# A change to a kernel

A Trainium2 kernel in Tile. Each change is traced through the code before it is run; then its result is given, and at the end why.

## The inputs

From the reference program:

~~~python
D_MODEL = 1024
BATCH = 1
SEQ = 1024
DEPTH = 1
GLA_HEADS = 4
GLA_DK = 64
GLA_DV = 128
GLA_RANK = 16
GLA_TAU = 16.0
GLA_CHUNK = 64
SGU_GROUPS = 4
SGU_DC = 128
SGU_CHUNK = 128
D_FF = 4 * D_MODEL
EPS = 1e-6
GLA_QK = GLA_HEADS * GLA_DK
GLA_V = GLA_HEADS * GLA_DV
SGU_W = SGU_GROUPS * SGU_DC
D_MIX = GLA_V + SGU_W
IN_SIZES = (GLA_QK, GLA_QK, GLA_V, GLA_V, GLA_RANK, GLA_RANK, SGU_W, SGU_W)
D_IN = GLA_QK * 2 + GLA_V * 2 + GLA_RANK * 2 + SGU_W * 2
SPLIT_POINTS = (GLA_QK, 2 * GLA_QK, 2 * GLA_QK + GLA_V, 2 * GLA_QK + 2 * GLA_V,
                2 * GLA_QK + 2 * GLA_V + GLA_RANK, 2 * GLA_QK + 2 * GLA_V + 2 * GLA_RANK,
                2 * GLA_QK + 2 * GLA_V + 2 * GLA_RANK + SGU_W)
_first_inputs = first_inputs
_narrow_inputs = first_inputs
D_MIX_2 = 2 * D_MODEL
D_SSM = D_MIX_2 // 2
SSM_HEAD_DIM = 64
SSM_HEADS = D_SSM // SSM_HEAD_DIM
SSM_GROUPS = 2
SSM_HEADS_PER_GROUP = SSM_HEADS // SSM_GROUPS
D_STATE = 128
D_CONV = 5
CHUNK = 128
def setup_inputs(seed=0):
    out = dict(first_inputs(seed))
    for name, value in second_inputs(seed + 1).items():
        if name != "x":
            out[name + "_2"] = value
    for name, value in third_inputs(seed + 2).items():
        if name != "x":
            out[name + "_3"] = value
    return out
def setup_inputs(seed=0):
    import zlib
    import numpy as np
    out = dict(_drawn_inputs(seed))
    spreads = {}
    factors = {}
    for name, (base, spread) in spreads.items():
        noise = np.random.default_rng([zlib.crc32(name.encode()), seed]).standard_normal(out[name].shape)
        drawn = base * np.exp(spread * noise) if base else spread * noise
        out[name] = __import__('jax').numpy.asarray(drawn.astype(out[name].dtype))
    for name, factor in factors.items():
        out[name] = (out[name] * factor).astype(out[name].dtype)
    return out
~~~

## The kernel

This version passes the check below. Parts that the changes do not touch are left out, as marked.

~~~python
import math
from contextlib import ExitStack
import numpy as np
import concourse.bass as bass
import concourse.tile as tile
from concourse import mybir
from concourse._compat import with_exitstack
from concourse.masks import make_identity
F32 = mybir.dt.float32
F32R = mybir.dt.float32r
BF16 = mybir.dt.bfloat16
U8 = mybir.dt.uint8
I32 = mybir.dt.int32
AF = mybir.ActivationFunctionType
OP = mybir.AluOpType
AX = mybir.AxisListType
PSUM = bass.MemoryType.PSUM
DRAM = bass.MemoryType.DRAM
S = 1024
NT = 8
ROW_BUFS = 34
PCOLS = {}
_n = 0
for _name, _w in (
    ("nm", 8), ("ba", 4), ("glag", 4), ("sgug", 4), ("nmlp", 8),
    ("leg", 8), ("leb", 8), ("cw2", 60), ("cb2", 12), ("subln", 1),
    ("ln3", 8), ("cw3", 248), ("cb3", 8), ("cng", 8), ("cnb", 8), ("bpw", 8), ("lb", 16),
    ("on", 8), ("peg", 8),
):
    PCOLS[_name] = (_n, _w)
    _n += _w
NPCOL = _n
class Kern:
    def __init__(self, ctx, tc, a):
        self.tc, self.nc, self.a = tc, tc.nc, a
        nc = self.nc
        e = ctx.enter_context
        self.cst = e(tc.tile_pool(name="cst", bufs=1))
        self.big = e(tc.tile_pool(name="big", bufs=2))
        self.rows = e(tc.tile_pool(name="rows", bufs=ROW_BUFS))
        self.sm = e(tc.tile_pool(name="sm", bufs=2))
        self.ps = e(tc.tile_pool(name="ps", bufs=2, space=PSUM))
        self.dr = e(tc.tile_pool(name="dr", bufs=1, space=DRAM))
        c = self.cst
        self.pv = c.tile([128, NPCOL], F32, name="pv")
        nc.sync.dma_start(self.pv, a["params"])
        self.ident = c.tile([128, 128], F32, name="ident")
        make_identity(nc, self.ident)
    def row(self, dt=F32, name="r", shape=(128, 1024)):
        return self.rows.tile(list(shape), dt, name=name, tag="row")
    def mm(self, shape=(128, 1024)):
        return self.ps.tile(list(shape), F32, name="mm", tag="mm")
    def tp(self, shape=(128, 4, 128)):
        return self.ps.tile(list(shape), F32, name="tp", tag="tp")
    def ax(self, shape=(128, 4, 128)):
        return self.ps.tile(list(shape), F32, name="ax", tag="ax")
    def small(self, shape, name, dt=F32, bufs=2):
        return self.sm.tile(list(shape), dt, name=name, tag=name, bufs=bufs)
    def p(self, name, i=0, n=1):
        o, w = PCOLS[name]
        return self.pv[:, o + i:o + i + n]
    def dram(self, name, shape, dt=F32):
        return self.dr.tile(list(shape), dt, name=name, tag=name)
    def bcast_row(self, name, n, off=0, dst=None):
        src = self.a[name]
        if dst is None:
            dst = self.row(name="bc_" + name)[:, :n]
        self.nc.sync.dma_start(dst, bass.AP(tensor=src.tensor, offset=src.offset + off, ap=[[0, 128], [1, n]]))
        return dst
    def weights(self, src, shape):
        nc = self.nc
        raw = self.big.tile([128, 2048], F32, name="wraw", tag="wraw")
        nc.sync.dma_start(raw, src)
        hi = self.big.tile([128, 2048], F32R, name="whi", tag="whi")
        lo = self.big.tile([128, 2048], F32R, name="wlo", tag="wlo")
        for s in (slice(0, 1024), slice(1024, 2048)):
            nc.scalar.copy(hi[:, s], raw[:, s])
            nc.vector.tensor_sub(lo[:, s], raw[:, s], hi[:, s].bitcast(F32))
        v = lambda t: t.rearrange("p (k c) -> p k c", k=shape[0])
        return v(hi), v(lo)
    def mm3(self, out, lhs, rhs, first=True, last=True):
        t = self.nc.tensor
        t.matmul(out, lhs[0], rhs[0], start=first, stop=False)
        t.matmul(out, lhs[0], rhs[1], start=False, stop=False)
        t.matmul(out, lhs[1], rhs[0], start=False, stop=last)
    def proj_t(self, w, j, hT, m=128):
        out = self.mm((m, 1024))
        nk = len(hT)
        for h in range(2):
            for k in range(nk):
                s = slice(h * 512, h * 512 + 512)
                c = slice(j * m, j * m + m)
                self.mm3(out[:, s], (w[0][:, k, c], w[1][:, k, c]), (hT[k][0][:, s], hT[k][1][:, s]),
                         k == 0, k == nk - 1)
        return out
    def proj_n(self, w, hT, toks, n):
        out = self.mm((128, len(toks), n))
        nk = len(hT)
        for i, t in enumerate(toks):
            s = slice(t * 128, t * 128 + 128)
            for k in range(nk):
                self.mm3(out[:, i], (hT[k][0][:, s], hT[k][1][:, s]), (w[0][:, k], w[1][:, k]),
                         k == 0, k == nk - 1)
        return out
    def split(self, src, name="h"):
        hi, lo = self.row(F32R, name + "h"), self.row(F32R, name + "l")
        self.nc.scalar.copy(hi, src)
        self.nc.vector.tensor_sub(lo, src, hi.bitcast(F32))
        return hi, lo
    def rsqrt(self, ssq, shape, scale, eps, name="rs"):
        nc = self.nc
        if len(shape) > 2:
            r = self.row(name=name, shape=[128, 3] + shape[1:])
            v, y, t = r[:, 0], r[:, 1], r[:, 2]
        else:
            v, y, t = (self.small(shape, name + x) for x in "vyt")
        nc.vector.tensor_scalar(v, ssq, scale, eps, op0=OP.mult, op1=OP.add)
        nc.vector.tensor_scalar(y.bitcast(I32), v.bitcast(I32), 1, None, op0=OP.logical_shift_right)
        nc.vector.tensor_scalar(y.bitcast(I32), y.bitcast(I32), -1, 0x5F3759DF, op0=OP.mult, op1=OP.add)
        nc.vector.tensor_scalar(v, v, -0.5, None, op0=OP.mult)
        for _ in range(3):
            nc.vector.tensor_mul(t, y, y)
            nc.vector.tensor_mul(t, t, v)
            nc.vector.scalar_tensor_tensor(y, t, 1.5, y, op0=OP.add, op1=OP.mult)
        return y
    def norm_t(self, X, g, eps, b=None, ln=False, keep=None):
        nc = self.nc
        hT = [(self.row(F32R, "hTh"), self.row(F32R, "hTl")) for _ in range(8)]
        for half in range(2):
            xn = []
            rs = None
            if not ln:
                ssq = self.small([128, 4], "ssq")
                for i in range(4):
                    j = self.row(BF16, "junk")
                    nc.scalar.activation(j, X[half * 4 + i], AF.Square, accum_out=ssq[:, i:i + 1])
                rs = self.rsqrt(ssq, [128, 4], 1.0 / 1024, eps)
            else:
                mv = self.small([128, 4, 2], "mv")
                for i in range(4):
                    st = self.small([128, 2, 6], "bst")
                    for s in range(2):
                        nc.vector.bn_stats(st[:, s], X[half * 4 + i][:, s * 512:s * 512 + 512])
                    nc.vector.bn_aggr(mv[:, i], st)
                rs = self.rsqrt(mv[:, :, 1], [128, 4], 1.0, eps)
            for i in range(4):
                x = X[half * 4 + i]
                y = self.row(name="xn")
                if ln:
                    nc.vector.tensor_scalar(y, x, mv[:, i, 0:1], rs[:, i:i + 1], op0=OP.subtract, op1=OP.mult)
                else:
                    nc.vector.tensor_scalar(y, x, rs[:, i:i + 1], None, op0=OP.mult)
                xn.append(y)
                if keep is not None:
                    keep(half * 4 + i, y)
            for k in range(8):
                p = self.tp()
                for i in range(4):
                    nc.tensor.transpose(p[:, i], xn[i][:, k * 128:k * 128 + 128], self.ident)
                s = slice(half * 512, half * 512 + 512)
                hi, lo = hT[k][0][:, s], hT[k][1][:, s]
                pf = p.rearrange("p a b -> p (a b)")
                gc = self.p(g, k)
                if b is None:
                    nc.scalar.activation(hi, pf, AF.Copy, scale=gc)
                    nc.vector.scalar_tensor_tensor(lo, pf, gc, hi.bitcast(F32), op0=OP.mult, op1=OP.subtract)
                else:
                    f = self.row(name="lnf", shape=(128, 512))
                    nc.scalar.activation(f, pf, AF.Identity, bias=self.p(b, k), scale=gc)
                    nc.scalar.copy(hi, f)
                    nc.vector.tensor_sub(lo, f, hi.bitcast(F32))
        return hT
    def load_rows(self, src):
        X = []
        for t in range(8):
            r = self.row(name="X")
            self.nc.sync.dma_start(r, src[t * 128:t * 128 + 128])
            X.append(r)
        return X
    def out_add(self, X, mixT, wname, g0):
        nc = self.nc
        for g in range(len(mixT) // 4):
            for c in range(2):
                w = self.weights(self.a[wname][g0 + g, c], (4, 512))
                for tpair in range(4):
                    t0 = tpair * 2
                    p = self.proj_n(w, mixT[g * 4:g * 4 + 4], (t0, t0 + 1), 512)
                    for i in range(2):
                        x = X[t0 + i][:, c * 512:c * 512 + 512]
                        nc.vector.tensor_add(x, p[:, i], x)
    def gate2(self, p, out):
        t = self.row(name="gt")
        self.nc.scalar.activation(t, p, AF.Tanh, scale=0.5)
        self.nc.vector.scalar_tensor_tensor(out, t, 1.0, p, op0=OP.add, op1=OP.mult)
def block(f):
    def g(K, X):
        with K.tc.tile_pool(name=f.__name__, bufs=1) as K.blk:
            return f(K, X)
    return g
@block
def block1(K, X):
    nc, a = K.nc, K.a
    hT = K.norm_t(X, "nm", 1e-6)
    mixd = K.dram("mixd1", [8, 128, 1024])
    gated = K.dram("gated1", [4, 128, 1024])
    wsT = K.blk.tile([128, 4, 128], F32, name="wsT")
    nc.sync.dma_start(wsT, a["wsT"])
    bsB = K.blk.tile([128, 4, 128], F32, name="bsB")
# ... lines 209 to 220 left out
        ssq = K.small([128, 8], "ssq8")
        nc.vector.tensor_reduce(ssq, sq, axis=AX.X, op=OP.add)
        rs = K.rsqrt(ssq, [128, 8], 1.0 / 128, 1e-6, "rs8")
# ... lines 224 to 232 left out
    for g in range(4):
        mx = K.row(name="sgu")
        for h in range(2):
            p = K.ax()
            for i in range(4):
                t = h * 4 + i
                nc.tensor.matmul(p[:, i], sv[t // 2][:, t % 2, g * 128:g * 128 + 128], wsT[:, g], start=True, stop=True)
            o = mx[:, h * 512:h * 512 + 512]
            nc.vector.scalar_tensor_tensor(o.rearrange("p (a b) -> p a b", a=4), p, K.p("sgug", g),
                                           bsB[:, g:g + 1].to_broadcast([128, 4, 128]), op0=OP.mult, op1=OP.add)
        nc.gpsimd.tensor_mul(mx, mx, su[g])
        nc.sync.dma_start(mixd[4 + g], mx)
    for g in range(2):
        w = K.weights(a["w_in1"][4 + g], (8, 256))
        for j in range(2):
            p = K.proj_t(w, j, hT)
            r = K.row(name="g1")
            K.gate2(p, r)
            nc.sync.dma_start(gated[2 * g + j], r)
    waf = K.row(name="waf", shape=(128, 8, 32))
    nc.sync.dma_start(waf, a["w_a1"])
    wah, wal = (K.row(F32R, n, (128, 8, 32)) for n in ("wah", "wal"))
    nc.scalar.copy(wah, waf)
    nc.vector.tensor_sub(wal, waf, wah.bitcast(F32))
    p = K.proj_t((wah, wal), 0, hT, 32)
    aT = K.row(name="aT")
    nc.scalar.copy(aT[:32], p)
    w2 = K.blk.tile([32, 4, 128], F32, name="w2a")
    nc.gpsimd.memset(w2, 0.0)
    nc.sync.dma_start(w2[0:16, :, 0:64], a["w_a2f"])
    nc.sync.dma_start(w2[16:32, :, 64:128], a["w_a2b"])
    scm = K.blk.tile([128, 1024], BF16, name="scm")
    nc.gpsimd.memset(scm, 1.0)
    scm3 = scm.rearrange("p (n c) -> p n c", c=64)
    nc.gpsimd.memset(scm3[0:64, :, 0:1], 0.0)
    nc.gpsimd.memset(scm3[64:128, :, 63:64], 0.0)
    C = []
    E1, M1 = [], []
    for h in range(4):
        p = K.mm()
        for s in range(2):
            nc.tensor.matmul(p[:, s * 512:s * 512 + 512], w2[:, h], aT[:32, s * 512:s * 512 + 512], start=True, stop=True)
        e, m = K.row(name="le"), K.row(name="lm")
        nc.scalar.activation(e, p, AF.Abs, bias=K.p("ba", h))
        nc.vector.tensor_scalar(m, p, K.p("ba", h), 0.0, op0=OP.add, op1=OP.min)
        nc.scalar.activation(e, e, AF.Exp, scale=-1.0)
        E1.append(e)
        M1.append(m)
    for h in range(4):
        e, m = E1[h], M1[h]
        nc.scalar.activation(e, e, AF.Ln, bias=1.0)
        nc.vector.tensor_sub(m, m, e)
        c = K.row(name="cum")
        nc.vector.tensor_tensor_scan(c[0:64], scm[0:64], m[0:64], 0.0, op0=OP.mult, op1=OP.add)
        nc.vector.tensor_tensor_scan(c[64:128, ::-1], scm[64:128, ::-1], m[64:128, ::-1], 0.0, op0=OP.mult, op1=OP.add)
        C.append(c)
    KD = [K.row(name="kd") for _ in range(4)]
    QD = [K.row(name="qd") for _ in range(4)]
    for dst, gi, sc in ((KD, 6, 1.0), (QD, 7, 0.125)):
        w = K.weights(a["w_in1"][gi], (8, 256))
        for j in range(2):
            p = K.proj_t(w, j, hT)
            for hh in range(2):
                src = p[64 * hh:64 * hh + 64]
                nc.scalar.activation(dst[2 * j + hh][0:64], src, AF.Copy, scale=sc)
                nc.vector.tensor_scalar(dst[2 * j + hh][64:128], src, sc, None, op0=OP.mult)
    V = [K.row(name="v", shape=(128, 2, 512)) for _ in range(4)]
    for g in range(2):
        w = K.weights(a["w_in1"][8 + g], (8, 256))
        for q in range(2):
            p = K.proj_n(w, hT, range(q * 4, q * 4 + 4), 256)
            for i in range(2):
                nc.scalar.copy(V[q * 2 + i][:, :, g * 256:g * 256 + 256], p[:, 2 * i:2 * i + 2])
    vt = lambda t, h: V[t // 2][:, t % 2, h * 128:h * 128 + 128]
    jp = K.row(name="jp", shape=(128, 128))
    nc.gpsimd.iota(jp, pattern=[[1, 128]], base=0, channel_multiplier=-1, allow_small_or_imprecise_dtypes=True)
    mk = K.blk.tile([128, 2, 128], U8, name="mk1")
    nc.vector.tensor_scalar(mk[:, 0], jp, 0.0, None, op0=OP.is_ge)
    nc.vector.tensor_scalar(mk[:, 1], jp, 0.0, None, op0=OP.is_lt)
    nc.vector.memset(mk[0:64, 0, 64:128], 0)
    nc.vector.memset(mk[64:128, 1, 0:64], 0)
    hg = K.small([128, 4], "hglag", bufs=1)
    nc.vector.tensor_scalar(hg, K.p("glag", 0, 4), 0.5, None, op0=OP.mult)
    for h in range(4):
        c = C[h]
        c3 = c.rearrange("p (n c) -> p n c", c=64)
        cm, cl, dec = (K.small([128, 16], n) for n in ("cm", "cl", "dec"))
        nc.vector.tensor_copy(cm[0:64], c3[0:64, :, 32])
        nc.vector.tensor_copy(cm[64:128], c3[64:128, :, 31])
        nc.vector.tensor_copy(cl[0:64], c3[0:64, :, 63])
        nc.vector.tensor_copy(cl[64:128], c3[64:128, :, 0])
        nc.scalar.activation(dec, cl, AF.Exp, scale=1.0 / 16)
        v3 = lambda t: t.rearrange("p (n c) -> p n c", c=64)
        d, dl = K.row(name="d"), K.row(name="dl")
        nc.vector.tensor_tensor(v3(d), c3, cm[:, :, None].to_broadcast([128, 16, 64]), op=OP.subtract)
        nc.gpsimd.tensor_tensor(v3(dl), c3, cl[:, :, None].to_broadcast([128, 16, 64]), op=OP.subtract)
        qi, ki, qb, kl = (K.row(name=n) for n in ("qi", "ki", "qb", "kl"))
        nc.scalar.activation(qi, d, AF.Exp, scale=1.0 / 16)
        nc.vector.tensor_mul(qi, qi, QD[h])
        nc.scalar.activation(ki, d, AF.Exp, scale=-1.0 / 16)
        nc.vector.tensor_mul(ki, ki, KD[h])
        nc.scalar.activation(qb, c, AF.Exp, scale=1.0 / 16)
        nc.gpsimd.tensor_mul(qb, qb, QD[h])
        nc.scalar.activation(kl, dl, AF.Exp, scale=-1.0 / 16)
        nc.vector.tensor_mul(kl, kl, KD[h])
        AT = K.row(name="AT", shape=(128, 8, 128))
        nc.gpsimd.memset(AT, 0.0)
        for half in range(2):
            for dr in range(2):
                p = K.ax()
                for i in range(4):
                    s = slice((half * 4 + i) * 128, (half * 4 + i) * 128 + 128)
                    pr = slice(64 * dr, 64 * dr + 64)
                    nc.tensor.matmul(p[:, i], ki[pr, s], qi[pr, s], start=True, stop=True)
                nc.vector.copy_predicated(AT[:, half * 4:half * 4 + 4], mk[:, dr:dr + 1].to_broadcast([128, 4, 128]), p)
        kn = K.row(name="kn", shape=(128, 8, 128))
        for half in range(2):
            p = K.tp()
            for i in range(4):
                t = half * 4 + i
                nc.tensor.transpose(p[:, i], kl[:, t * 128:t * 128 + 128], K.ident)
            nc.scalar.copy(kn[:, half * 4:half * 4 + 4], p)
        kv = [K.row(name="kv", shape=(128, 8, 128)) for _ in range(2)]
        for q in range(2):
            for u in range(2):
                p = K.ax()
                pr = slice(64 * u, 64 * u + 64)
                for i in range(4):
                    t = q * 4 + i
                    nc.tensor.matmul(p[:, i], kn[pr, t], vt(t, h)[pr], start=True, stop=True)
                nc.scalar.copy(kv[q][:, u::2], p)
        Si = [K.row(name="Si", shape=(128, 8, 128)) for _ in range(2)]
        at = lambda L, n: L[n // 8][:, n % 8]
        nc.gpsimd.memset(at(Si, 0)[0:64], 0.0)
        nc.gpsimd.memset(at(Si, 15)[64:128], 0.0)
        for n in range(15):
            f, b = slice(0, 64), slice(64, 128)
            m = 15 - n
            nc.vector.scalar_tensor_tensor(at(Si, n + 1)[f], at(Si, n)[f], dec[f, n:n + 1], at(kv, n)[f], op0=OP.mult, op1=OP.add)
            nc.vector.scalar_tensor_tensor(at(Si, m - 1)[b], at(Si, m)[b], dec[b, m:m + 1], at(kv, m)[b], op0=OP.mult, op1=OP.add)
        on = K.row(name="on", shape=(128, 8, 128))
        for half in range(2):
            p = K.ax()
            for i in range(4):
                t = half * 4 + i
                nc.tensor.matmul(p[:, i], AT[:, t], vt(t, h), start=True, stop=False, skip_group_check=True)
                for u in range(2):
                    n = 2 * t + u
                    nc.tensor.matmul(p[64 * u:64 * u + 64, i], qb[:, n * 64:n * 64 + 64], at(Si, n), start=False, stop=True, skip_group_check=True)
            nc.scalar.copy(on[:, half * 4:half * 4 + 4], p)
        sq = K.row(name="osq", shape=(128, 8, 128))
        nc.gpsimd.tensor_mul(sq, on, on)
        ssq = K.small([128, 8], "ssq8")
        nc.vector.tensor_reduce(ssq, sq, axis=AX.X, op=OP.add)
        rs = K.rsqrt(ssq, [128, 8], 1.0 / 128, 1e-6, "rs8")
        nc.vector.tensor_tensor(on, on, rs[:, :, None].to_broadcast([128, 8, 128]), op=OP.mult)
        gt = K.row(name="gl")
        nc.sync.dma_start(gt, gated[h])
        mx = K.row(name="mxg")
        for half in range(2):
            p = K.tp()
            for i in range(4):
                nc.tensor.transpose(p[:, i], on[:, half * 4 + i], K.ident)
            s = slice(half * 512, half * 512 + 512)
            nc.vector.scalar_tensor_tensor(mx[:, s], p.rearrange("p a b -> p (a b)"), hg[:, h:h + 1], gt[:, s], op0=OP.mult, op1=OP.mult)
        nc.sync.dma_start(mixd[h], mx)
    X = K.load_rows(a["x"])
    for part in (1, 0):
        mixT = []
        for k in range(4):
            r = K.row(name="mixr")
            nc.sync.dma_start(r, mixd[part * 4 + k])
            mixT.append(K.split(r, "mx"))
        K.out_add(X, mixT, "w_out1", part)
    K.dbg("x_mix", X)
    hT = K.norm_t(X, "nmlp", 1e-6)
    for g in range(8):
        h1 = []
        for u in range(2):
            w = K.weights(a["w_mlp1"][2 * g + u], (8, 256))
            for j in range(2):
                p = K.proj_t(w, j, hT)
                r, s = K.row(name="mr"), K.row(name="ms")
                hi, lo = K.row(F32R, "m1h"), K.row(F32R, "m1l")
                nc.scalar.activation(r, p, AF.Relu)
                nc.vector.scalar_tensor_tensor(s, p, 0.0, r, op0=OP.max, op1=OP.mult)
                nc.scalar.activation(hi, r, AF.Square)
                nc.vector.tensor_sub(lo, s, hi.bitcast(F32))
                h1.append((hi, lo))
        K.out_add(X, h1, "w_mlp2", g)
    K.dbg("x_mlp", X)
    gB = K.bcast_row("final_norm_g", 1024)
    for half in range(2):
        ssq = K.small([128, 4], "ssq")
        for i in range(4):
            j = K.row(BF16, "junk")
            nc.scalar.activation(j, X[half * 4 + i], AF.Square, accum_out=ssq[:, i:i + 1])
        rs = K.rsqrt(ssq, [128, 4], 1.0 / 1024, 1e-6)
        for i in range(4):
            x = X[half * 4 + i]
            nc.vector.scalar_tensor_tensor(x, x, rs[:, i:i + 1], gB, op0=OP.mult, op1=OP.mult)
    return X
ALPHA = 2.0 ** 0.25
LAM_INIT = 0.8 - 0.6 * math.exp(0.0)
def ln_rows(K, X, g, b, eps):
    nc = K.nc
    for half in range(2):
        mv = K.small([128, 4, 2], "mv")
        for i in range(4):
            st = K.small([128, 2, 6], "bst")
            for s in range(2):
                nc.vector.bn_stats(st[:, s], X[half * 4 + i][:, s * 512:s * 512 + 512])
            nc.vector.bn_aggr(mv[:, i], st)
        rs = K.rsqrt(mv[:, :, 1], [128, 4], 1.0, eps)
        for i in range(4):
            x = X[half * 4 + i]
            nc.vector.tensor_scalar(x, x, mv[:, i, 0:1], rs[:, i:i + 1], op0=OP.subtract, op1=OP.mult)
            nc.gpsimd.tensor_mul(x, x, g)
            nc.vector.tensor_add(x, x, b)
def quad_rsqrt(K, sq, ones, scale, eps):
    p = K.ax((128, 2, 128))
    for hf in range(2):
        for j in range(4):
            t = hf * 4 + j
            K.nc.tensor.matmul(p[32 * j:32 * j + 32, hf], ones[:, 0:32], sq[:, t * 128:t * 128 + 128], start=True, stop=True)
    return K.rsqrt(p, [128, 2, 128], scale, eps, "rsq")
def spread(K, rs, x, out):
    for hf in range(2):
        p = K.tp()
        for j in range(4):
            K.nc.tensor.matmul(p[:, j], K.ident[:, 32 * j:32 * j + 1].to_broadcast([128, 128]), rs[:, hf], start=True, stop=True)
        s = slice(hf * 512, hf * 512 + 512)
        K.nc.vector.tensor_tensor(out[:, s], p.rearrange("p a b -> p (a b)"), x[:, s], op=OP.mult)
@block
def block2(K, X):
# ... lines 468 to 471 left out
    nc.gpsimd.tensor_scalar(bA, bA, ALPHA, None, op0=OP.mult)
    def keep(t, y):
        nc.gpsimd.tensor_mul(X[t], y, gA)
        nc.gpsimd.tensor_add(X[t], X[t], bA)
        nc.sync.dma_start(hd[t], X[t])
    hT = K.norm_t(X, "leg", 1e-5, b="leb", ln=True, keep=keep)
    xd = K.dram("xd", [8, 128, 1024])
    cwh = K.blk.tile([128, 72], F32, name="cwh")
# ... lines 480 to 482 left out
    BN = [K.row(name="BN", shape=(128, 4, 2, 128)) for _ in range(2)]
# ... lines 484 to 519 left out
    sb = lambda n: K.blk.tile([128, 8, 32], F32, name=n)
# ... lines 521 to 531 left out
    pb = K.blk.tile([128, 32 + 32 + 16], F32, name="pb")
# ... lines 533 to 539 left out
    nc.scalar.activation(u, u, AF.Exp, scale=-1.0)
# ... lines 541 to 556 left out
    tri = K.blk.tile([128, 2, 128], F32, name="tri")
    nc.vector.tensor_scalar(tri[:, 0], jp, 0.0, None, op0=OP.is_ge)
    nc.vector.tensor_scalar(tri[:, 1], jp, 0.0, None, op0=OP.is_le)
    ones = K.blk.tile([128, 128], F32, name="ones")
# ... lines 561 to 602 left out
    vd = K.dram("vd", [8, 128, 8, 128])
    qd, kd, gd = (K.dram(n, [8, 128, 1024]) for n in ("qd", "kd", "gd"))
    mixd = K.dram("mixd2", [16, 128, 1024])
    def z_group(g):
        w = K.weights(a["w_z"][g], (8, 256))
        for q in range(2):
            p = K.proj_n(w, hT, range(q * 4, q * 4 + 4), 256)
            r = K.row(name="z", shape=(128, 4, 256))
            K.gate2(p.rearrange("p a b -> p (a b)"), r.rearrange("p a b -> p (a b)"))
            nc.sync.dma_start(zd[q * 4:q * 4 + 4].rearrange("t p c -> p t c")[:, :, g * 256:g * 256 + 256], r)
    def qkvg_group(g):
        for name, dst in (("w_q", qd), ("w_k", kd), ("w_g", gd)):
# ... lines 615 to 633 left out
    ssg = K.blk.tile([128, 1024], F32, name="ssg")
    K.bcast_row("ssm_norm_g", 1024, dst=ssg)
    nc.gpsimd.tensor_scalar(ssg, ssg, 0.5, None, op0=OP.mult)
    def ssd_chunk(c):
# ... lines 638 to 648 left out
        for d in range(2):
            for g in range(2):
                R = K.row(name="R", shape=(128, 8, 128))
# ... lines 652 to 681 left out
        ssq = K.small([128, 2], "ssq2")
# ... lines 683 to 685 left out
        rs = K.rsqrt(ssq, [128, 2], 0.25 / 512, 1e-5, "rs2")
# ... lines 687 to 704 left out
    lam = K.blk.tile([128, 2], F32, name="lam")
# ... lines 706 to 708 left out
    nlam = K.blk.tile([128, 1], F32, name="nlam")
    nc.vector.scalar_tensor_tensor(nlam, lam[:, 1:2], -LAM_INIT, lam[:, 0:1], op0=OP.add, op1=OP.subtract)
    sg = K.blk.tile([128, 1], F32, name="sgl")
    nc.vector.tensor_scalar(sg, K.p("subln"), 0.5 * (1.0 - LAM_INIT), None, op0=OP.mult)
    dist = K.blk.tile([128, 1920], mybir.dt.float16, name="dist")
# ... lines 714 to 718 left out
    for h in range(8):
        slope = 2.0 ** -(h + 1)
        Q, KH, KL = [], [], []
# ... lines 722 to 739 left out
        gt = K.row(name="ga")
        nc.sync.dma_start(gt, gd[h])
        oT = K.row(name="oT")
        for qp in range(4):
            wh = K.big.tile([128, 8, 256], F32R, name="wTh", tag="whi")
            wl = K.big.tile([128, 8, 256], F32R, name="wTl", tag="wlo")
            for u in range(2):
                qt = 2 * qp + u
                E = []
# ... lines 749 to 782 left out
        rs = quad_rsqrt(K, sq, ones, 1.0 / 128, 1e-5)
        mx = K.row(name="mxa")
        spread(K, rs, oT, mx)
        nc.vector.scalar_tensor_tensor(mx, mx, sg, gt, op0=OP.mult, op1=OP.mult)
        nc.sync.dma_start(mixd[8 + h], mx)
    X = []
    for t in range(8):
        r = K.row(name="X")
        nc.sync.dma_start(r, hd[t])
        X.append(r)
    for part in range(4):
        mixT = []
        for k in range(4):
            r = K.row(name="mixr")
            nc.sync.dma_start(r, mixd[part * 4 + k])
            mixT.append(K.split(r, "mx"))
        K.out_add(X, mixT, "w_out2", part)
    gB, bB = K.bcast_row("ln_g2", 1024), K.bcast_row("ln_b2", 1024)
    ln_rows(K, X, gB, bB, 1e-5)
    return X
@block
def block3(K, X):
    nc, a = K.nc, K.a
    xd = K.dram("xd3", [8, 128, 1024])
    for t in range(8):
        nc.sync.dma_start(xd[t], X[t])
    hT = K.norm_t(X, "ln3", 1e-6)
    yd, cgd, hgd = (K.dram(n, [8, 128, 1024]) for n in ("yd3", "cgd3", "hgd3"))
    mixd = K.dram("mixd3", [8, 128, 1024])
    lbt = K.blk.tile([128, 4, 8], F32, name="lbt")
# ... lines 813 to 821 left out
    ong = K.blk.tile([128, 8], F32, name="ong")
    nc.vector.tensor_scalar(ong, K.p("on", 0, 8), 0.25, None, op0=OP.mult)
    ctr = K.blk.tile([128, 128], F32, name="ctr")
    nc.vector.tensor_scalar(ctr, K.ident, 1.0 / 128, None, op0=OP.subtract)
    ones = K.blk.tile([128, 32], F32, name="ones3")
    nc.gpsimd.memset(ones, 1.0)
    lvm = K.blk.tile([128, 6, 512], U8, name="lvm")
# ... lines 829 to 837 left out
    def conv_block(j):
# ... lines 839 to 846 left out
        nc.scalar.activation(y, v, AF.Identity, scale=wc(30), bias=K.p("cb3", j))
# ... lines 848 to 856 left out
        rs = quad_rsqrt(K, sq, ones, 1.0 / 128, 1e-6)
        spread(K, rs, y, y)
        nc.scalar.activation(y, y, AF.Identity, scale=K.p("cng", j), bias=K.p("cnb", j))
        nc.scalar.activation(sq, y, AF.Tanh, scale=0.5)
        nc.vector.scalar_tensor_tensor(y, sq, 1.0, y, op0=OP.add, op1=OP.mult)
        nc.sync.dma_start(yd[j], y)
    def gate_group(name, g, dst):
        w = K.weights(a[name][g], (8, 256))
        for j in range(2):
            p = K.proj_t(w, j, hT)
            r = K.row(name="g3")
            K.gate2(p, r)
            nc.sync.dma_start(dst[2 * g + j], r)
    def hgrn_v(g):
        w = K.weights(a["w_hi"][g], (8, 256))
        V = [K.row(name="v3", shape=(128, 4, 2, 128)) for _ in range(2)]
        for q in range(2):
            p = K.proj_n(w, hT, range(q * 4, q * 4 + 4), 256)
            nc.scalar.copy(V[q].rearrange("p a b c -> p (a b c)"), p.rearrange("p a b -> p (a b)"))
        return V
    def hgrn(h, V):
        vt = lambda t: V[t // 4][:, t % 4, h % 2]
# ... lines 879 to 885 left out
        nc.scalar.activation(k, p, AF.Sigmoid, scale=-1.0)
        nc.vector.tensor_scalar(F, F, oml[:, h:h + 1], lb[:, h:h + 1], op0=OP.mult, op1=OP.add)
        nc.vector.tensor_scalar(k, k, oml[:, h:h + 1], None, op0=OP.mult)
        AT = K.row(name="AT3", shape=(128, 8, 128))
        for half in range(2):
# ... lines 891 to 917 left out
        kn = K.row(name="kn3", shape=(128, 8, 128))
        for half in range(2):
# ... lines 920 to 925 left out
        for qq in range(2):
# ... lines 927 to 936 left out
        on = K.row(name="on3", shape=(128, 8, 128))
        for half in range(2):
# ... lines 939 to 949 left out
        ssq = K.small([128, 8], "ssq8")
        nc.vector.tensor_reduce(ssq, sq, axis=AX.X, op=OP.add)
        rs = K.rsqrt(ssq, [128, 8], 0.25 / 128, 1e-6, "rs8")
        nc.vector.tensor_tensor(on, on, rs[:, :, None].to_broadcast([128, 8, 128]), op=OP.mult)
        gt = K.row(name="gl3")
        nc.sync.dma_start(gt, hgd[h])
        mx = K.row(name="mx3")
        for half in range(2):
# ... lines 958 to 963 left out
    for g in range(4):
        conv_block(2 * g)
        conv_block(2 * g + 1)
        V = hgrn_v(g)
# ... lines 968 to 976 left out
    X = []
    mixT = []
# ... lines 979 to 982 left out
    for g in range(4):
        w = K.weights(a["w_pw2"][g], (8, 256))
        for j in range(2):
            b = 2 * g + j
            p = K.proj_t(w, j, yT)
            r, gt = K.row(name="pw"), K.row(name="pwg")
            nc.sync.dma_start(gt, cgd[b])
            nc.scalar.activation(r, p, AF.Identity, scale=0.5, bias=K.p("bpw", b))
            nc.vector.scalar_tensor_tensor(r, r, 0.5, gt, op0=OP.mult, op1=OP.mult)
            nc.sync.dma_start(yd[b], r)
    for part in range(4):
        mixT = []
        for k in range(4):
            r = K.row(name="mixr")
            nc.sync.dma_start(r, (yd if part < 2 else mixd)[(part % 2) * 4 + k])
            mixT.append(K.split(r, "mx"))
        K.out_add(X, mixT, "w_out3", part)
    hT = K.norm_t(X, "peg", 1e-6)
    wp = []
    pT = []
    for k in range(2):
        r = K.row(name="wpp")
        nc.sync.dma_start(r, a["w_pp"][k])
        wp.append(K.split(r, "wp"))
        r = K.row(name="pT")
        nc.sync.dma_start(r, a["pT"][k])
# ... lines 1009 to 1027 left out
    for half in range(2):
        ssq = K.small([128, 4], "ssq")
# ... lines 1030 to 1032 left out
        rs = K.rsqrt(ssq, [128, 4], 1.0 / 1024, 1e-6)
        for i in range(4):
            t = half * 4 + i
            nc.vector.scalar_tensor_tensor(X[t], X[t], rs[:, i:i + 1], gB, op0=OP.mult, op1=OP.mult)
            nc.sync.dma_start(a["out"][t * 128:t * 128 + 128], X[t])
def _cols(w, order, n=256):
    w = w.reshape(8, 128, w.shape[-1])
    return np.ascontiguousarray(np.stack([w[:, :, c:c + n].transpose(1, 0, 2).reshape(128, 8 * n) for c in order]))
def _rows4(w):
    g = w.shape[0] // 512
    w = w.reshape(g, 4, 128, 2, 512)
    return np.ascontiguousarray(w.transpose(0, 3, 2, 1, 4).reshape(g, 2, 128, 2048))
def _kcol(v):
    return v.reshape(-1, 128).T
# ... lines 1047 to 1110 left out
def tile_three_blocks(ctx, tc, a):
    K = Kern(ctx, tc, a)
    K.dbg = lambda name, X: None
    X = K.load_rows(a["x"])
    X = block1(K, X)
    X = block2(K, X)
    block3(K, X)
def kernel(**inputs):
# ... lines 1119 to 1122 left out
    for name, v in layout(inputs).items():
        v = np.ascontiguousarray(v)
        arrays[f"in_{name}_dram"] = v
        a[name] = nc.dram_tensor(f"in_{name}_dram", v.shape, mybir.dt.from_np(v.dtype), kind="ExternalInput").ap()
    a["out"] = nc.dram_tensor("out_0_dram", (S, 1024), F32, kind="ExternalOutput").ap()
# ... lines 1128 to 1132 left out
~~~

## The check

Each version is built for the chip and then run in the instruction-level simulator with its race detector on. The run must end, and the outputs must be finite and agree with the reference within bounds. A version can fail by a data race, a semaphore race, a deadlock, NaN or inf, wrong values, a read of memory that it has not written, or a refusal by the build. The simulator fills memory that was never written with NaN and refuses most reads of bytes that still belong to an earlier tile. Tile gives a tile its slot at its first write; tiles of one tag take their slots in the order in which the code first writes them, while other ready work may be reordered; a deadlock over slots is found when the kernel is built. The race detector takes semaphore waits and drains, with what follows from them, as order. Queue order serves between TensorE's matmuls and transposes, except in the row-tile case below; on another engine it does not order a compute instruction's write after an earlier compute instruction's read, whatever the distance. It also counts as data races, when nothing orders them, two engines on one PSUM bank and 32-partition quadrant, reads included; two matmuls from different row tiles of one tiling mode into one bank and quadrant; and two Pool instructions in which different Q7 cores both read or both write the same 16 partitions, the cores being counted from each operand's start partition. A wait on an engine's compute instruction covers its earlier compute instructions. Most reads of SBUF or PSUM bytes last written under another tensor's name are refused, padding included.

## Change 1, to the kernel above

~~~diff
--- before.py
+++ after.py
@@ -33,6 +33,7 @@
 class Kern:
     def __init__(self, ctx, tc, a):
         self.tc, self.nc, self.a = tc, tc.nc, a
+        self.pool_low = False
         nc = self.nc
         e = ctx.enter_context
         self.cst = e(tc.tile_pool(name="cst", bufs=1))
@@ -69,13 +70,14 @@
         return dst
     def weights(self, src, shape):
         nc = self.nc
+        low = nc.gpsimd if self.pool_low else nc.vector
         raw = self.big.tile([128, 2048], F32, name="wraw", tag="wraw")
         nc.sync.dma_start(raw, src)
         hi = self.big.tile([128, 2048], F32R, name="whi", tag="whi")
         lo = self.big.tile([128, 2048], F32R, name="wlo", tag="wlo")
         for s in (slice(0, 1024), slice(1024, 2048)):
             nc.scalar.copy(hi[:, s], raw[:, s])
-            nc.vector.tensor_sub(lo[:, s], raw[:, s], hi[:, s].bitcast(F32))
+            low.tensor_sub(lo[:, s], raw[:, s], hi[:, s].bitcast(F32))
         v = lambda t: t.rearrange("p (k c) -> p k c", k=shape[0])
         return v(hi), v(lo)
     def mm3(self, out, lhs, rhs, first=True, last=True):
@@ -114,14 +116,14 @@
             v, y, t = r[:, 0], r[:, 1], r[:, 2]
         else:
             v, y, t = (self.small(shape, name + x) for x in "vyt")
+        k, d = 0.703952253, 1.0 + 3.1e-7
         nc.vector.tensor_scalar(v, ssq, scale, eps, op0=OP.mult, op1=OP.add)
         nc.vector.tensor_scalar(y.bitcast(I32), v.bitcast(I32), 1, None, op0=OP.logical_shift_right)
-        nc.vector.tensor_scalar(y.bitcast(I32), y.bitcast(I32), -1, 0x5F3759DF, op0=OP.mult, op1=OP.add)
-        nc.vector.tensor_scalar(v, v, -0.5, None, op0=OP.mult)
-        for _ in range(3):
+        nc.vector.tensor_scalar(y.bitcast(I32), y.bitcast(I32), -1, 0x5F1FFFF9, op0=OP.mult, op1=OP.add)
+        for c, e in ((-1.0, 2.38924456), (-0.5 * k ** 3 * d, 1.5 * k * d)):
             nc.vector.tensor_mul(t, y, y)
-            nc.vector.tensor_mul(t, t, v)
-            nc.vector.scalar_tensor_tensor(y, t, 1.5, y, op0=OP.add, op1=OP.mult)
+            nc.vector.scalar_tensor_tensor(t, t, c, v, op0=OP.mult, op1=OP.mult)
+            nc.vector.scalar_tensor_tensor(y, t, e, y, op0=OP.add, op1=OP.mult)
         return y
     def norm_t(self, X, g, eps, b=None, ln=False, keep=None):
         nc = self.nc
@@ -132,8 +134,9 @@
             if not ln:
                 ssq = self.small([128, 4], "ssq")
                 for i in range(4):
-                    j = self.row(BF16, "junk")
-                    nc.scalar.activation(j, X[half * 4 + i], AF.Square, accum_out=ssq[:, i:i + 1])
+                    y = self.row(name="xn")
+                    nc.scalar.activation(y, X[half * 4 + i], AF.Square, accum_out=ssq[:, i:i + 1])
+                    xn.append(y)
                 rs = self.rsqrt(ssq, [128, 4], 1.0 / 1024, eps)
             else:
                 mv = self.small([128, 4, 2], "mv")
@@ -145,14 +148,14 @@
                 rs = self.rsqrt(mv[:, :, 1], [128, 4], 1.0, eps)
             for i in range(4):
                 x = X[half * 4 + i]
-                y = self.row(name="xn")
                 if ln:
+                    y = self.row(name="xn")
+                    xn.append(y)
                     nc.vector.tensor_scalar(y, x, mv[:, i, 0:1], rs[:, i:i + 1], op0=OP.subtract, op1=OP.mult)
                 else:
-                    nc.vector.tensor_scalar(y, x, rs[:, i:i + 1], None, op0=OP.mult)
-                xn.append(y)
+                    nc.vector.tensor_scalar(xn[i], x, rs[:, i:i + 1], None, op0=OP.mult)
                 if keep is not None:
-                    keep(half * 4 + i, y)
+                    keep(half * 4 + i, xn[i])
             for k in range(8):
                 p = self.tp()
                 for i in range(4):
@@ -177,17 +180,26 @@
             self.nc.sync.dma_start(r, src[t * 128:t * 128 + 128])
             X.append(r)
         return X
-    def out_add(self, X, mixT, wname, g0):
-        nc = self.nc
-        for g in range(len(mixT) // 4):
-            for c in range(2):
-                w = self.weights(self.a[wname][g0 + g, c], (4, 512))
-                for tpair in range(4):
-                    t0 = tpair * 2
-                    p = self.proj_n(w, mixT[g * 4:g * 4 + 4], (t0, t0 + 1), 512)
-                    for i in range(2):
-                        x = X[t0 + i][:, c * 512:c * 512 + 512]
-                        nc.vector.tensor_add(x, p[:, i], x)
+    def out_add(self, X, mixT, wname, g0, last=False):
+        order = [(c, t) for c in range(2) for t in range(4)]
+        if last:
+            order.sort(key=lambda x: x[1])
+        w = {}
+        for c, tpair in order:
+            if c not in w:
+                w[c] = self.weights(self.a[wname][g0, c], (4, 512))
+            t0 = tpair * 2
+            p = self.proj_n(w[c], mixT, (t0, t0 + 1), 512)
+            for i in range(2):
+                x = X[t0 + i][:, c * 512:c * 512 + 512]
+                self.nc.vector.tensor_add(x, p[:, i], x)
+    def mix_rows(self, d, k0):
+        out = []
+        for k in range(4):
+            r = self.row(name="mixr")
+            self.nc.sync.dma_start(r, d[k0 + k])
+            out.append(self.split(r, "mx"))
+        return out
     def gate2(self, p, out):
         t = self.row(name="gt")
         self.nc.scalar.activation(t, p, AF.Tanh, scale=0.5)
@@ -242,21 +254,14 @@
                                            bsB[:, g:g + 1].to_broadcast([128, 4, 128]), op0=OP.mult, op1=OP.add)
         nc.gpsimd.tensor_mul(mx, mx, su[g])
         nc.sync.dma_start(mixd[4 + g], mx)
-    for g in range(2):
-        w = K.weights(a["w_in1"][4 + g], (8, 256))
-        for j in range(2):
-            p = K.proj_t(w, j, hT)
-            r = K.row(name="g1")
-            K.gate2(p, r)
-            nc.sync.dma_start(gated[2 * g + j], r)
     waf = K.row(name="waf", shape=(128, 8, 32))
     nc.sync.dma_start(waf, a["w_a1"])
     wah, wal = (K.row(F32R, n, (128, 8, 32)) for n in ("wah", "wal"))
     nc.scalar.copy(wah, waf)
     nc.vector.tensor_sub(wal, waf, wah.bitcast(F32))
     p = K.proj_t((wah, wal), 0, hT, 32)
-    aT = K.row(name="aT")
-    nc.scalar.copy(aT[:32], p)
+    aT = K.blk.tile([32, 1024], F32, name="aT")
+    nc.scalar.copy(aT, p)
     w2 = K.blk.tile([32, 4, 128], F32, name="w2a")
     nc.gpsimd.memset(w2, 0.0)
     nc.sync.dma_start(w2[0:16, :, 0:64], a["w_a2f"])
@@ -266,44 +271,6 @@
     scm3 = scm.rearrange("p (n c) -> p n c", c=64)
     nc.gpsimd.memset(scm3[0:64, :, 0:1], 0.0)
     nc.gpsimd.memset(scm3[64:128, :, 63:64], 0.0)
-    C = []
-    E1, M1 = [], []
-    for h in range(4):
-        p = K.mm()
-        for s in range(2):
-            nc.tensor.matmul(p[:, s * 512:s * 512 + 512], w2[:, h], aT[:32, s * 512:s * 512 + 512], start=True, stop=True)
-        e, m = K.row(name="le"), K.row(name="lm")
-        nc.scalar.activation(e, p, AF.Abs, bias=K.p("ba", h))
-        nc.vector.tensor_scalar(m, p, K.p("ba", h), 0.0, op0=OP.add, op1=OP.min)
-        nc.scalar.activation(e, e, AF.Exp, scale=-1.0)
-        E1.append(e)
-        M1.append(m)
-    for h in range(4):
-        e, m = E1[h], M1[h]
-        nc.scalar.activation(e, e, AF.Ln, bias=1.0)
-        nc.vector.tensor_sub(m, m, e)
-        c = K.row(name="cum")
-        nc.vector.tensor_tensor_scan(c[0:64], scm[0:64], m[0:64], 0.0, op0=OP.mult, op1=OP.add)
-        nc.vector.tensor_tensor_scan(c[64:128, ::-1], scm[64:128, ::-1], m[64:128, ::-1], 0.0, op0=OP.mult, op1=OP.add)
-        C.append(c)
-    KD = [K.row(name="kd") for _ in range(4)]
-    QD = [K.row(name="qd") for _ in range(4)]
-    for dst, gi, sc in ((KD, 6, 1.0), (QD, 7, 0.125)):
-        w = K.weights(a["w_in1"][gi], (8, 256))
-        for j in range(2):
-            p = K.proj_t(w, j, hT)
-            for hh in range(2):
-                src = p[64 * hh:64 * hh + 64]
-                nc.scalar.activation(dst[2 * j + hh][0:64], src, AF.Copy, scale=sc)
-                nc.vector.tensor_scalar(dst[2 * j + hh][64:128], src, sc, None, op0=OP.mult)
-    V = [K.row(name="v", shape=(128, 2, 512)) for _ in range(4)]
-    for g in range(2):
-        w = K.weights(a["w_in1"][8 + g], (8, 256))
-        for q in range(2):
-            p = K.proj_n(w, hT, range(q * 4, q * 4 + 4), 256)
-            for i in range(2):
-                nc.scalar.copy(V[q * 2 + i][:, :, g * 256:g * 256 + 256], p[:, 2 * i:2 * i + 2])
-    vt = lambda t, h: V[t // 2][:, t % 2, h * 128:h * 128 + 128]
     jp = K.row(name="jp", shape=(128, 128))
     nc.gpsimd.iota(jp, pattern=[[1, 128]], base=0, channel_multiplier=-1, allow_small_or_imprecise_dtypes=True)
     mk = K.blk.tile([128, 2, 128], U8, name="mk1")
@@ -313,38 +280,64 @@
     nc.vector.memset(mk[64:128, 1, 0:64], 0)
     hg = K.small([128, 4], "hglag", bufs=1)
     nc.vector.tensor_scalar(hg, K.p("glag", 0, 4), 0.5, None, op0=OP.mult)
-    for h in range(4):
-        c = C[h]
-        c3 = c.rearrange("p (n c) -> p n c", c=64)
+    kd, qd = K.dram("kd1", [4, 64, 1024]), K.dram("qd1", [4, 64, 1024])
+    vd = K.dram("vd1", [4, 128, 8, 128])
+    for dst, gi, sc in ((kd, 6, 1.0), (qd, 7, 0.125)):
+        w = K.weights(a["w_in1"][gi], (8, 256))
+        for j in range(2):
+            p = K.proj_t(w, j, hT)
+            r = K.row(name="kq")
+            nc.scalar.activation(r, p, AF.Copy, scale=sc)
+            nc.sync.dma_start(dst[2 * j:2 * j + 2].rearrange("h d t -> (h d) t"), r)
+    for g in range(2):
+        w = K.weights(a["w_in1"][8 + g], (8, 256))
+        for q in range(2):
+            p = K.proj_n(w, hT, range(q * 4, q * 4 + 4), 256)
+            r = K.row(name="v", shape=(128, 4, 2, 128))
+            nc.scalar.copy(r.rearrange("p a b c -> p (a b c)"), p.rearrange("p a b -> p (a b)"))
+            for j in range(2):
+                nc.sync.dma_start(vd[2 * g + j][:, q * 4:q * 4 + 4], r[:, :, j])
+    v3 = lambda t: t.rearrange("p (n c) -> p n c", c=64)
+    def decays(h):
+        e, m = K.row(name="le"), K.row(name="lm")
+        for s in range(2):
+            sl = slice(s * 512, s * 512 + 512)
+            p = K.ax((128, 512))
+            nc.tensor.matmul(p, w2[:, h], aT[:, sl], start=True, stop=True)
+            nc.scalar.activation(e[:, sl], p, AF.Abs, bias=K.p("ba", h))
+            nc.vector.tensor_scalar(m[:, sl], p, K.p("ba", h), 0.0, op0=OP.add, op1=OP.min)
+        nc.scalar.activation(e, e, AF.Exp, scale=-1.0)
+        nc.scalar.activation(e, e, AF.Ln, bias=1.0)
+        nc.vector.tensor_sub(m, m, e)
+        c = K.row(name="cum")
+        nc.vector.tensor_tensor_scan(c[0:64], scm[0:64], m[0:64], 0.0, op0=OP.mult, op1=OP.add)
+        nc.vector.tensor_tensor_scan(c[64:128, ::-1], scm[64:128, ::-1], m[64:128, ::-1], 0.0, op0=OP.mult, op1=OP.add)
+        return c
+    def gla(h, c):
+        kk, qq, V = K.row(name="kk"), K.row(name="qq"), K.row(name="V", shape=(128, 8, 128))
+        for u in range(2):
+            nc.sync.dma_start(kk[64 * u:64 * u + 64], kd[h])
+            nc.sync.dma_start(qq[64 * u:64 * u + 64], qd[h])
+        nc.sync.dma_start(V, vd[h])
+        c3 = v3(c)
         cm, cl, dec = (K.small([128, 16], n) for n in ("cm", "cl", "dec"))
         nc.vector.tensor_copy(cm[0:64], c3[0:64, :, 32])
         nc.vector.tensor_copy(cm[64:128], c3[64:128, :, 31])
         nc.vector.tensor_copy(cl[0:64], c3[0:64, :, 63])
         nc.vector.tensor_copy(cl[64:128], c3[64:128, :, 0])
         nc.scalar.activation(dec, cl, AF.Exp, scale=1.0 / 16)
-        v3 = lambda t: t.rearrange("p (n c) -> p n c", c=64)
-        d, dl = K.row(name="d"), K.row(name="dl")
-        nc.vector.tensor_tensor(v3(d), c3, cm[:, :, None].to_broadcast([128, 16, 64]), op=OP.subtract)
-        nc.gpsimd.tensor_tensor(v3(dl), c3, cl[:, :, None].to_broadcast([128, 16, 64]), op=OP.subtract)
-        qi, ki, qb, kl = (K.row(name=n) for n in ("qi", "ki", "qb", "kl"))
-        nc.scalar.activation(qi, d, AF.Exp, scale=1.0 / 16)
-        nc.vector.tensor_mul(qi, qi, QD[h])
-        nc.scalar.activation(ki, d, AF.Exp, scale=-1.0 / 16)
-        nc.vector.tensor_mul(ki, ki, KD[h])
-        nc.scalar.activation(qb, c, AF.Exp, scale=1.0 / 16)
-        nc.gpsimd.tensor_mul(qb, qb, QD[h])
-        nc.scalar.activation(kl, dl, AF.Exp, scale=-1.0 / 16)
-        nc.vector.tensor_mul(kl, kl, KD[h])
-        AT = K.row(name="AT", shape=(128, 8, 128))
-        nc.gpsimd.memset(AT, 0.0)
-        for half in range(2):
-            for dr in range(2):
-                p = K.ax()
-                for i in range(4):
-                    s = slice((half * 4 + i) * 128, (half * 4 + i) * 128 + 128)
-                    pr = slice(64 * dr, 64 * dr + 64)
-                    nc.tensor.matmul(p[:, i], ki[pr, s], qi[pr, s], start=True, stop=True)
-                nc.vector.copy_predicated(AT[:, half * 4:half * 4 + 4], mk[:, dr:dr + 1].to_broadcast([128, 4, 128]), p)
+        qi, ki, kl = (K.row(name=n) for n in ("qi", "ki", "kl"))
+        nc.vector.tensor_tensor(v3(kl), c3, cl[:, :, None].to_broadcast([128, 16, 64]), op=OP.subtract)
+        nc.scalar.activation(kl, kl, AF.Exp, scale=-1.0 / 16)
+        nc.vector.tensor_mul(kl, kl, kk)
+        nc.vector.tensor_tensor(v3(qi), c3, cm[:, :, None].to_broadcast([128, 16, 64]), op=OP.subtract)
+        nc.scalar.activation(ki, qi, AF.Exp, scale=-1.0 / 16)
+        nc.vector.tensor_mul(ki, ki, kk)
+        nc.scalar.activation(qi, qi, AF.Exp, scale=1.0 / 16)
+        nc.vector.tensor_mul(qi, qi, qq)
+        nc.scalar.activation(c, c, AF.Exp, scale=1.0 / 16)
+        nc.gpsimd.tensor_mul(c, c, qq)
+        qb = c
         kn = K.row(name="kn", shape=(128, 8, 128))
         for half in range(2):
             p = K.tp()
@@ -359,8 +352,18 @@
                 pr = slice(64 * u, 64 * u + 64)
                 for i in range(4):
                     t = q * 4 + i
-                    nc.tensor.matmul(p[:, i], kn[pr, t], vt(t, h)[pr], start=True, stop=True)
+                    nc.tensor.matmul(p[:, i], kn[pr, t], V[pr, t], start=True, stop=True)
                 nc.scalar.copy(kv[q][:, u::2], p)
+        AT = K.row(name="AT", shape=(128, 8, 128))
+        nc.gpsimd.memset(AT, 0.0)
+        for half in range(2):
+            for dr in range(2):
+                p = K.ax()
+                for i in range(4):
+                    s = slice((half * 4 + i) * 128, (half * 4 + i) * 128 + 128)
+                    pr = slice(64 * dr, 64 * dr + 64)
+                    nc.tensor.matmul(p[:, i], ki[pr, s], qi[pr, s], start=True, stop=True)
+                nc.vector.copy_predicated(AT[:, half * 4:half * 4 + 4], mk[:, dr:dr + 1].to_broadcast([128, 4, 128]), p)
         Si = [K.row(name="Si", shape=(128, 8, 128)) for _ in range(2)]
         at = lambda L, n: L[n // 8][:, n % 8]
         nc.gpsimd.memset(at(Si, 0)[0:64], 0.0)
@@ -375,7 +378,7 @@
             p = K.ax()
             for i in range(4):
                 t = half * 4 + i
-                nc.tensor.matmul(p[:, i], AT[:, t], vt(t, h), start=True, stop=False, skip_group_check=True)
+                nc.tensor.matmul(p[:, i], AT[:, t], V[:, t], start=True, stop=False, skip_group_check=True)
                 for u in range(2):
                     n = 2 * t + u
                     nc.tensor.matmul(p[64 * u:64 * u + 64, i], qb[:, n * 64:n * 64 + 64], at(Si, n), start=False, stop=True, skip_group_check=True)
@@ -386,24 +389,40 @@
         nc.vector.tensor_reduce(ssq, sq, axis=AX.X, op=OP.add)
         rs = K.rsqrt(ssq, [128, 8], 1.0 / 128, 1e-6, "rs8")
         nc.vector.tensor_tensor(on, on, rs[:, :, None].to_broadcast([128, 8, 128]), op=OP.mult)
+        return on
+    def gla_out(h, on):
         gt = K.row(name="gl")
         nc.sync.dma_start(gt, gated[h])
-        mx = K.row(name="mxg")
         for half in range(2):
             p = K.tp()
             for i in range(4):
                 nc.tensor.transpose(p[:, i], on[:, half * 4 + i], K.ident)
             s = slice(half * 512, half * 512 + 512)
-            nc.vector.scalar_tensor_tensor(mx[:, s], p.rearrange("p a b -> p (a b)"), hg[:, h:h + 1], gt[:, s], op0=OP.mult, op1=OP.mult)
-        nc.sync.dma_start(mixd[h], mx)
+            nc.vector.scalar_tensor_tensor(gt[:, s], p.rearrange("p a b -> p (a b)"), hg[:, h:h + 1], gt[:, s], op0=OP.mult, op1=OP.mult)
+        return gt
+    def gates(g):
+        w = K.weights(a["w_in1"][4 + g], (8, 256))
+        for j in range(2):
+            p = K.proj_t(w, j, hT)
+            r = K.row(name="g1")
+            K.gate2(p, r)
+            nc.sync.dma_start(gated[2 * g + j], r)
+    C = [decays(0), decays(1)]
+    o = gla(0, C[0])
+    gates(0)
+    mix = [gla_out(0, o)]
+    C.append(decays(2))
+    o = gla(1, C[1])
+    mix.append(gla_out(1, o))
+    gates(1)
+    C.append(decays(3))
+    o = gla(2, C[2])
+    mix.append(gla_out(2, o))
     X = K.load_rows(a["x"])
-    for part in (1, 0):
-        mixT = []
-        for k in range(4):
-            r = K.row(name="mixr")
-            nc.sync.dma_start(r, mixd[part * 4 + k])
-            mixT.append(K.split(r, "mx"))
-        K.out_add(X, mixT, "w_out1", part)
+    K.out_add(X, K.mix_rows(mixd, 4), "w_out1", 1)
+    o = gla(3, C[3])
+    mix.append(gla_out(3, o))
+    K.out_add(X, [K.split(m, "mx") for m in mix], "w_out1", 0, last=True)
     K.dbg("x_mix", X)
     hT = K.norm_t(X, "nmlp", 1e-6)
     for g in range(8):
@@ -419,13 +438,13 @@
                 nc.scalar.activation(hi, r, AF.Square)
                 nc.vector.tensor_sub(lo, s, hi.bitcast(F32))
                 h1.append((hi, lo))
-        K.out_add(X, h1, "w_mlp2", g)
+        K.out_add(X, h1, "w_mlp2", g, last=g == 7)
     K.dbg("x_mlp", X)
     gB = K.bcast_row("final_norm_g", 1024)
     for half in range(2):
         ssq = K.small([128, 4], "ssq")
         for i in range(4):
-            j = K.row(BF16, "junk")
+            j = K.row(name="junk")
             nc.scalar.activation(j, X[half * 4 + i], AF.Square, accum_out=ssq[:, i:i + 1])
         rs = K.rsqrt(ssq, [128, 4], 1.0 / 1024, 1e-6)
         for i in range(4):
@@ -791,12 +810,7 @@
         nc.sync.dma_start(r, hd[t])
         X.append(r)
     for part in range(4):
-        mixT = []
-        for k in range(4):
-            r = K.row(name="mixr")
-            nc.sync.dma_start(r, mixd[part * 4 + k])
-            mixT.append(K.split(r, "mx"))
-        K.out_add(X, mixT, "w_out2", part)
+        K.out_add(X, K.mix_rows(mixd, part * 4), "w_out2", part, last=part == 3)
     gB, bB = K.bcast_row("ln_g2", 1024), K.bcast_row("ln_b2", 1024)
     ln_rows(K, X, gB, bB, 1e-5)
     return X
@@ -991,12 +1005,7 @@
             nc.vector.scalar_tensor_tensor(r, r, 0.5, gt, op0=OP.mult, op1=OP.mult)
             nc.sync.dma_start(yd[b], r)
     for part in range(4):
-        mixT = []
-        for k in range(4):
-            r = K.row(name="mixr")
-            nc.sync.dma_start(r, (yd if part < 2 else mixd)[(part % 2) * 4 + k])
-            mixT.append(K.split(r, "mx"))
-        K.out_add(X, mixT, "w_out3", part)
+        K.out_add(X, K.mix_rows(yd if part < 2 else mixd, (part % 2) * 4), "w_out3", part, last=part == 3)
     hT = K.norm_t(X, "peg", 1e-6)
     wp = []
     pT = []
~~~

### Trace

1. The hunks in order:
   - `pool_low = False`; `weights` picks the engine for `lo`.
   - `rsqrt`: new magic constant, two iterations, `v` no longer scaled by -0.5.
   - `norm_t`: Square writes an F32 "xn" row, later overwritten by the normalised row.
   - `out_add`: one group, optional tile order; `mix_rows` factored out.
   - block1: `aT` moves to `blk`; k, q and v go through DRAM `kd1`, `qd1`, `vd1`; `decays` uses `ax` instead of `mm`; the head loop becomes `gla`, `gla_out`, `gates`, with mix rows kept in SBUF.
   - F32 junk row; callers in block2 and block3 use `mix_rows` and `last`.

2. Does `low` ever reach Pool? The only printed assignment is `self.pool_low = False`, so `low` is `nc.vector`, the former instruction.

3. Is `rsqrt` still a reciprocal square root? `y` starts at 0x5F1FFFF9 minus the shifted bits. Trip one: t = -1·y²·v, then y1 = y(2.38924456 - v·y²). This is the tuned first step with factor k = 0.703952253 left out, so the true estimate is k·y1. Newton on k·y1 gives k·y1(1.5 - 0.5·v·k²·y1²) = y1(1.5k - 0.5k³·v·y1²). The second pair, `(-0.5 * k ** 3 * d, 1.5 * k * d)`, is exactly that times d. The first step's error of about 6.5e-4 becomes about 1.5·(6.5e-4)² = 6.3e-7, one-sided, and d = 1 + 3.1e-7 centres it.
   The integer step runs in an fp32 ALU, so near 2^30 it rounds by up to 64 units, below 1e-5 relative; the iterations absorb it. `v` must be positive and unscaled here: the deleted `-0.5` line has its factor in c. `scalar_tensor_tensor(t, t, c, v)` has two SBUF inputs even when `ssq` is PSUM, since `v` was copied first. The values hold.

4. `norm_t`: is `xn[i]` overwritten too early, or read while holding squares? The overwrite reads `rs`, which comes from `ssq`, which the Squares write; all four have therefore finished. The transposes read after the vector write, a dependency Tile tracks. In the `ln` branch the row is appended before its write, and `keep` gets `xn[i]` after it. Slots: X 8, hT 16, xn 4 for each half, at most 32 of 34 even if no half-0 row is freed.

5. `out_add`: every visible list has four entries (`h1` is u×j = 4), so dropping the `g` loop loses nothing. With `last`, the stable sort gives (0,0),(1,0),(0,1),(1,1),…,(1,3). Both `w[0]` and `w[1]` are live: two each of `wraw`, `whi`, `wlo`, and `bufs=2` holds them. The next `weights` waits only for earlier copies, subtractions and matmuls. Each (c,t) is added once, on a disjoint column half. No cycle.

6. `aT = K.blk.tile([32, 1024], F32)` adds 4096 bytes. Rows 139264, big 49152, pv 437·4 = 1748, ident 512, block1's printed tiles 4·2048 + 256 + 4096 = 12544: 203220 of about 212,800 bytes. The small pool and the left-out lines of block1 share about 9,600. The small tiles named are mostly 16 to 96 bytes, two copies each; a sum over unseen names cannot be formed, but a few KiB is the scale. Nothing printed overflows.

7. k and q layout. For j=0, `proj_t` gives head 0 in partitions 0–63 and head 1 in 64–127; `dst[0:2].rearrange("h d t -> (h d) t")` puts them in `kd[0]`, `kd[1]`. `gla` loads `kd[h]` into both halves of `kk`, as the old pair of copies did. The scales 1.0 and 0.125 stay. For j=1, heads 2 and 3. All four are written before the first `gla`.
   v: `p` is [128,4,256], flattened identically to `r` [128,4,2,128]; `vd[2g+j][:, q*4:q*4+4]` takes `r[:, :, j]`. For g=1,q=1,j=1: head 3, tokens 4–7. So `V[:, t]` equals the old `vt(t, h)`.

8. `decays`: each `ax` tile of [128,512] F32 is one 2 KiB bank, and the matmul fills it with start set. ScalarE and VectorE both read it; two engines on one bank would collide. The two accesses are of one tile, and Tile serialises same-bank accesses from two engines within a tensor. Both halves of `e` and `m` are written before the full-row Exp and subtraction. PSUM stays mm 4 + tp 2 + ax 2 = 8 banks.

9. `gla`: is `c` destroyed early? `cm`, `cl`, `kl` and `qi` read `c3` first; then Exp overwrites `c` and Pool multiplies by `qq`. The write waits on those reads as tile dependencies. `qi` first holds the difference; `ki` reads it with scale -1/16 before `qi` is exponentiated in place. `kl` likewise is differenced, exponentiated, then multiplied by `kk`. The formulas agree with the removed ones. Operands of the moved subtraction are legal on VectorE.
   Every partition read of `kk`, `qq`, `V` comes from a load; `AT` gets its memset before `copy_predicated`.

10. Row slots, by code order. `gla(0)`: hT 16, C 2, then kk, qq, V, qi, ki, kl, kn, kv×2, AT, Si×2, on, osq: 14 more, 32 with nothing freed. `gla(1)`: hT 16, one mix row, C1 and C2, plus 14 = 33. `gates(1)` is hT's last use, so `gla(2)` is far lower. `load_rows` and `mix_rows`: 3 mix + C3 + X 8 + split 8 + one raw row = 21. `gla(3)` after it: 3 + 1 + 8 + 14 = 26, plus 8 splits = 34 if those have not yet gone, and their release depends only on earlier matmuls. The last split: 4 + 8 + 8 = 20. MLP: hT 16, X 8, h1 6, then r, s, hi, lo: 34, unchanged. No release sits behind a later first write.

11. Could Pool instructions on reused slots conflict? `qq` is last read by the Pool multiply and its slot may go to `AT` or to `Si`, one of whose memsets starts at partition 64. The release of `qq` depends on all its accessors, the Pool multiply included. Pool order alone would not suffice, as the Trainium skill says of the Q7 cores; the semaphore is Tile's to emit. The written row `c` is read by TensorE before its release, which orders later writers.

12. Gates: `gates(0)` writes `gated[0]`, `[1]` before `gla_out(0)` and `(1)`; `gates(1)` writes 2 and 3 before `gla_out(2)` and `(3)`. `mixd[0..3]` is no longer written and no longer read: only `K.mix_rows(mixd, 4)` remains. `gla_out` writes `gt` in place, elementwise at equal indices. `mix` order 0–3 matches part 0 of `w_out1`. Block2 and block3 callers keep the same indices, `(part % 2) * 4` included.

13. Weighing: no certain fault appears. The riskiest new access is the in-place `nc.gpsimd.tensor_mul(c, c, qq)` with the slot reuse after it; the tile releases cover it, and `qb = c` is read only after it. The remaining uncertainty is the unseen space total and Pool slot reuse. The forecast is that the version passes.

Verdict before the run: it passes the check (chance of passing: 86 in 100).

### Result

The version passed the check.

## Why change 1 passed

A near version produced NaN or inf:

~~~text
NonfiniteError: gated1_277 has 131072 nan elements, 100%
~~~

From that version to this one:

~~~diff
--- before.py
+++ after.py
@@ -390,4 +390,6 @@
         rs = K.rsqrt(ssq, [128, 8], 1.0 / 128, 1e-6, "rs8")
         nc.vector.tensor_tensor(on, on, rs[:, :, None].to_broadcast([128, 8, 128]), op=OP.mult)
+        return on
+    def gla_out(h, on):
         gt = K.row(name="gl")
         nc.sync.dma_start(gt, gated[h])
@@ -407,14 +409,18 @@
             nc.sync.dma_start(gated[2 * g + j], r)
     C = [decays(0), decays(1)]
-    mix = [gla(0, C[0])]
+    o = gla(0, C[0])
     gates(0)
+    mix = [gla_out(0, o)]
     C.append(decays(2))
-    mix.append(gla(1, C[1]))
+    o = gla(1, C[1])
+    mix.append(gla_out(1, o))
     gates(1)
     C.append(decays(3))
-    mix.append(gla(2, C[2]))
+    o = gla(2, C[2])
+    mix.append(gla_out(2, o))
     X = K.load_rows(a["x"])
     K.out_add(X, K.mix_rows(mixd, 4), "w_out1", 1)
-    mix.append(gla(3, C[3]))
+    o = gla(3, C[3])
+    mix.append(gla_out(3, o))
     K.out_add(X, [K.split(m, "mx") for m in mix], "w_out1", 0, last=True)
     K.dbg("x_mix", X)
~~~

The place most easily broken is the DRAM buffer `gated1`. The removed loop filled all of it early; now `gates(0)` and `gates(1)` fill two heads each, among the head calls. Tile takes dependencies from the order in which the code makes the accesses, so a load written before its store gets no wait on that store.

In the near version the load `nc.sync.dma_start(gt, gated[h])` stood inside `gla`, and `mix = [gla(0, C[0])]` came before `gates(0)`. Head 0 thus read `gated[0]` before anything had written it. The message agrees: 131072 NaN elements at 100% is 128·1024, one head's slice of the [4, 128, 1024] buffer. It names the buffer and no instruction, but this is the only load of `gated` in the printed code, and the repair that passed does no more than move it and its transposes and multiply behind `gates(0)`. Heads 1, 2 and 3 already followed their stores there.

The split puts the load into `gla_out`, and the order `o = gla(0, C[0])`, `gates(0)`, `mix = [gla_out(0, o)]` makes the store precede it. `gates(0)` writes `gated[0]` and `gated[1]`; `gates(1)` writes the other two before `gla_out(2, o)`.

The deciding rule is the checker's: memory never written holds NaN. The order comes from the code.

On a chip. No chip run of this version is shown, and a pass in the simulator leaves that open.

The trace in hindsight. Step 12 decided it: it set `gates(0)` before `gla_out(0)` and `(1)`, and `gates(1)` before `(2)` and `(3)`, which is what the near version broke for head 0. Step 13 named the in-place Pool multiply as the riskiest access instead; the near run points to the `gated` load.

Step 4 is false in "at most 32 of 34 even if no half-0 row is freed": with `b` given, as in block2, an `lnf` row comes on top, so the count reaches at least 33.

Step 6 rested on left-out lines and a guess at the small pool's scale; its printed sum of 203220 recounts. The pass settles the open doubts about total space and Pool slot reuse for this check.

To carry over. When a block that fills a DRAM buffer is cut into pieces and moved among its readers, list for each index the store and the first load in code order, starting with the first trip.
